# Sample tile's closing gate and embedding step (pg, pe, output store) packed into the four 32-column groups of the PE array

A Trainium2 kernel in raw Bass, reviewed for correctness before it was run.

## The reference

~~~python
import math
import jax, jax.numpy as jnp
from jax import lax
import numpy as np
D_MODEL = 1024
BATCH = 1
SEQ = 512
DEPTH = 1
DEC_BATCH = 8
DEC_SEQ = 1
PAST_LEN = 4096
PAGE_SIZE = 128
PLE_DIM = 256
A_WIDTH = D_MODEL
A_GROUPS = 8
A_GROUP_DIM = A_WIDTH // A_GROUPS
A_CHUNK = 128
GLA_HEADS = 4
GLA_DK = D_MODEL // 2 // GLA_HEADS
GLA_DV = D_MODEL // GLA_HEADS
GLA_RANK = 16
GLA_TAU = 16.0
GLA_CHUNK = 16
PEER_HEADS = 8
PEER_NKEYS = 128
PEER_N = PEER_NKEYS * PEER_NKEYS
PEER_DKEY = 256
PEER_TOPK = 16
PEER_BLOCK = 128
DEEPNORM_ALPHA = (2.0 * DEPTH) ** 0.25
DEEPNORM_BETA = (8.0 * DEPTH) ** -0.25
LN_EPS = 1e-5
IN_SIZES = (A_WIDTH, A_WIDTH, GLA_HEADS * GLA_DK, GLA_HEADS * GLA_DK, GLA_HEADS * GLA_DV, GLA_HEADS * GLA_DV, GLA_RANK, D_MODEL, D_MODEL)
IN_COLS = sum(IN_SIZES)
kernel_name = 'hybrid_gmlp_gla_peer_decoder_step'
def _layernorm(x, g, b):
    xf = x.astype(jnp.float32)
    mu = jnp.mean(xf, axis=-1, keepdims=True)
    var = jnp.mean(jnp.square(xf - mu), axis=-1, keepdims=True)
    return ((xf - mu) * lax.rsqrt(var + LN_EPS) * g + b).astype(x.dtype)
def _chunk_spatial_gate(u, v, w_s, b_s):
    bsz, L, _ = v.shape
    c = min(L, A_CHUNK)
    n = L // c
    mask = jnp.tril(jnp.ones((c, c), dtype=bool))
    w = jnp.where(mask, w_s[:, :c, :c], 0)
    vc = v.reshape(bsz, n, c, A_GROUPS, A_GROUP_DIM)
    z = jnp.einsum('gts,bnsgd->bntgd', w, vc) + b_s[:, :c].T[:, :, None]
    return u * z.reshape(bsz, L, A_WIDTH)
def _gla_chunk(S, qkvg):
    q, k, v, g = qkvg
    c = q.shape[1]
    b = jnp.cumsum(g, axis=1)
    o_inter = jnp.einsum('bthk,bhkv->bthv', q * jnp.exp(b), S)
    mask = jnp.tril(jnp.ones((c, c), dtype=bool))[None, :, :, None, None]
    diff = b[:, :, None] - b[:, None, :]
    decay = jnp.where(mask, jnp.exp(jnp.minimum(diff, 0.0)), 0.0)
    att = jnp.einsum('bthk,bshk,btshk->bhts', q, k, decay)
    o = o_inter + jnp.einsum('bhts,bshv->bthv', att, v)
    b_last = b[:, -1]
    S_new = jnp.exp(b_last)[..., None] * S + jnp.einsum('bshk,bshv->bhkv', k * jnp.exp(b_last[:, None] - b), v)
    return S_new, o
def _gla(q, k, v, g, S0):
    bsz, L = q.shape[:2]
    c = math.gcd(L, GLA_CHUNK)
    n = L // c
    def to_chunks(t):
        return jnp.moveaxis(t.reshape(bsz, n, c, *t.shape[2:]), 1, 0)
    S_fin, o = lax.scan(_gla_chunk, S0, (to_chunks(q), to_chunks(k), to_chunks(v), to_chunks(g)))
    o = jnp.moveaxis(o, 0, 1).reshape(bsz, L, GLA_HEADS, GLA_DV)
    return o, S_fin
def _peer(x, w_q, keys, u_tab, v_tab):
    bsz, L, d = x.shape
    T = bsz * L
    blk = math.gcd(T, PEER_BLOCK)
    half = PEER_DKEY // 2
    keys_f = keys.astype(jnp.float32)
    def block(xb):
        q = (xb @ w_q).reshape(blk, PEER_HEADS, 2, half).astype(jnp.float32)
        mu = jnp.mean(q, axis=-1, keepdims=True)
        q = (q - mu) * lax.rsqrt(jnp.mean(jnp.square(q - mu), axis=-1, keepdims=True) + LN_EPS)
        s = jnp.einsum('thpd,hpnd->thpn', q, keys_f)
        s1, i1 = lax.top_k(s[:, :, 0], PEER_TOPK)
        s2, i2 = lax.top_k(s[:, :, 1], PEER_TOPK)
        cand = (s1[..., :, None] + s2[..., None, :]).reshape(blk, PEER_HEADS, PEER_TOPK * PEER_TOPK)
        sc, ci = lax.top_k(cand, PEER_TOPK)
        e1 = jnp.take_along_axis(i1, ci // PEER_TOPK, axis=-1)
        e2 = jnp.take_along_axis(i2, ci % PEER_TOPK, axis=-1)
        idx = e1 * PEER_NKEYS + e2
        gate = jax.nn.softmax(sc, axis=-1)
        h = jax.nn.gelu(jnp.einsum('thkd,td->thk', u_tab[idx], xb).astype(jnp.float32))
        w = (gate * h).astype(xb.dtype)
        return jnp.einsum('thk,thkd->td', w, v_tab[idx])
    y = lax.map(block, x.reshape(T // blk, blk, d))
    return y.reshape(bsz, L, d)
def _layer(x, p, S0, w_in, w_s, b_s, ln_v_g, ln_v_b, w_gk, b_gk, gla_norm_g, w_br_a, w_br_b, w_o,
           ln1_g, ln1_b, peer_wq, peer_keys, peer_u, peer_v, ln2_g, ln2_b, w_pe, w_pg):
    bsz, L, _ = x.shape
    proj = x @ w_in
    splits = np.cumsum(IN_SIZES)[:-1].tolist()
    ua, va, q, k, v, r, gk_low, g_a, g_b = jnp.split(proj, splits, axis=-1)
    va_n = _layernorm(jax.nn.gelu(va), ln_v_g, ln_v_b)
    y_a = _chunk_spatial_gate(jax.nn.gelu(ua), va_n, w_s, b_s)
    qf = q.reshape(bsz, L, GLA_HEADS, GLA_DK).astype(jnp.float32) * (GLA_DK ** -0.5)
    kf = k.reshape(bsz, L, GLA_HEADS, GLA_DK).astype(jnp.float32)
    vf = v.reshape(bsz, L, GLA_HEADS, GLA_DV).astype(jnp.float32)
    log_a = jax.nn.log_sigmoid((gk_low @ w_gk + b_gk).astype(jnp.float32)).reshape(bsz, L, GLA_HEADS, GLA_DK) / GLA_TAU
    o, S_new = _gla(qf, kf, vf, log_a, S0.astype(jnp.float32))
    o = o * lax.rsqrt(jnp.mean(jnp.square(o), axis=-1, keepdims=True) + LN_EPS) * gla_norm_g.astype(jnp.float32)
    y_b = jax.nn.silu(r) * o.reshape(bsz, L, GLA_HEADS * GLA_DV).astype(x.dtype)
    m = jax.nn.sigmoid(g_a) * (y_a @ w_br_a) + jax.nn.sigmoid(g_b) * (y_b @ w_br_b)
    x1 = _layernorm(DEEPNORM_ALPHA * x + m @ w_o, ln1_g, ln1_b)
    x2 = _layernorm(DEEPNORM_ALPHA * x1 + _peer(x1, peer_wq, peer_keys, peer_u, peer_v), ln2_g, ln2_b)
    x3 = x2 + (p @ w_pe) * jax.nn.sigmoid(x2 @ w_pg)
    c = min(L, A_CHUNK)
    return x3, S_new, va_n[:, L - c:]
def setup_inputs(seed: int = 0) -> dict:
    key = jax.random.key(seed)
    ks = jax.random.split(key, 32)
    def nrm(k, shape, scale):
        return jax.random.normal(k, shape, jnp.float32) * scale
    return {
        'x_prompt': nrm(ks[0], (BATCH, SEQ, D_MODEL), 1.0),
        'x_sample': nrm(ks[1], (DEC_BATCH, DEC_SEQ, D_MODEL), 1.0),
        'state_gla': nrm(ks[2], (DEPTH, DEC_BATCH, GLA_HEADS, GLA_DK, GLA_DV), 0.5),
        'p_prompt': nrm(ks[3], (DEPTH, BATCH, SEQ, PLE_DIM), 1.0),
        'p_sample': nrm(ks[4], (DEPTH, DEC_BATCH, DEC_SEQ, PLE_DIM), 1.0),
        'w_in': nrm(ks[5], (DEPTH, D_MODEL, IN_COLS), D_MODEL ** -0.5),
        'w_s': nrm(ks[6], (DEPTH, A_GROUPS, A_CHUNK, A_CHUNK), A_CHUNK ** -0.5),
        'b_s': 1.0 + nrm(ks[7], (DEPTH, A_GROUPS, A_CHUNK), 0.1),
        'ln_v_g': 1.0 + nrm(ks[8], (DEPTH, A_WIDTH), 0.05),
        'ln_v_b': nrm(ks[9], (DEPTH, A_WIDTH), 0.02),
        'w_gk': nrm(ks[10], (DEPTH, GLA_RANK, GLA_HEADS * GLA_DK), GLA_RANK ** -0.5),
        'b_gk': nrm(ks[11], (DEPTH, GLA_HEADS * GLA_DK), 0.1),
        'gla_norm_g': 1.0 + nrm(ks[12], (DEPTH, GLA_DV), 0.05),
        'w_br_a': nrm(ks[13], (DEPTH, A_WIDTH, D_MODEL), A_WIDTH ** -0.5),
        'w_br_b': nrm(ks[14], (DEPTH, GLA_HEADS * GLA_DV, D_MODEL), (GLA_HEADS * GLA_DV) ** -0.5),
        'w_o': nrm(ks[15], (DEPTH, D_MODEL, D_MODEL), DEEPNORM_BETA * D_MODEL ** -0.5),
        'ln1_g': 1.0 + nrm(ks[16], (DEPTH, D_MODEL), 0.05),
        'ln1_b': nrm(ks[17], (DEPTH, D_MODEL), 0.02),
        'peer_wq': nrm(ks[18], (DEPTH, D_MODEL, PEER_HEADS * PEER_DKEY), D_MODEL ** -0.5),
        'peer_keys': nrm(ks[19], (DEPTH, PEER_HEADS, 2, PEER_NKEYS, PEER_DKEY // 2), (PEER_DKEY // 2) ** -0.5),
        'peer_u': nrm(ks[20], (DEPTH, PEER_N, D_MODEL), D_MODEL ** -0.5),
        'peer_v': nrm(ks[21], (DEPTH, PEER_N, D_MODEL), DEEPNORM_BETA),
        'ln2_g': 1.0 + nrm(ks[22], (DEPTH, D_MODEL), 0.05),
        'ln2_b': nrm(ks[23], (DEPTH, D_MODEL), 0.02),
        'w_pe': nrm(ks[24], (DEPTH, PLE_DIM, D_MODEL), PLE_DIM ** -0.5),
        'w_pg': nrm(ks[25], (DEPTH, D_MODEL, D_MODEL), D_MODEL ** -0.5),
    }
def reference(x_prompt, x_sample, state_gla, p_prompt, p_sample, w_in, w_s, b_s, ln_v_g, ln_v_b, w_gk, b_gk,
              gla_norm_g, w_br_a, w_br_b, w_o, ln1_g, ln1_b, peer_wq, peer_keys, peer_u, peer_v, ln2_g, ln2_b,
              w_pe, w_pg):
    yp, ys = x_prompt, x_sample
    gla_p, gla_s, cv_p, cv_s = [], [], [], []
    for i in range(DEPTH):
        params = (w_in[i], w_s[i], b_s[i], ln_v_g[i], ln_v_b[i], w_gk[i], b_gk[i], gla_norm_g[i], w_br_a[i],
                  w_br_b[i], w_o[i], ln1_g[i], ln1_b[i], peer_wq[i], peer_keys[i], peer_u[i], peer_v[i],
                  ln2_g[i], ln2_b[i], w_pe[i], w_pg[i])
        s0_prompt = jnp.zeros((x_prompt.shape[0], GLA_HEADS, GLA_DK, GLA_DV), jnp.float32)
        yp, sp, vp = _layer(yp, p_prompt[i], s0_prompt, *params)
        ys, ss, vs = _layer(ys, p_sample[i], state_gla[i], *params)
        gla_p.append(sp)
        gla_s.append(ss)
        cv_p.append(vp)
        cv_s.append(vs)
    return (yp, ys, jnp.stack(gla_p), jnp.stack(gla_s), jnp.stack(cv_p), jnp.stack(cv_s))
_drawn_inputs = setup_inputs
def setup_inputs(seed=0):
    import zlib
    import numpy as np
    out = dict(_drawn_inputs(seed))
    spreads = {}
    factors = {'ln_v_b': 2.857, 'ln2_b': 3.224}
    for name, (base, spread) in spreads.items():
        noise = np.random.default_rng([zlib.crc32(name.encode()), seed]).standard_normal(out[name].shape)
        drawn = base * np.exp(spread * noise) if base else spread * noise
        out[name] = __import__('jax').numpy.asarray(drawn.astype(out[name].dtype))
    for name, factor in factors.items():
        out[name] = (out[name] * factor).astype(out[name].dtype)
    return out
~~~

## The kernel before

This version passed the check below.

Parts that the change does not touch are left out, as marked.

~~~python
import math
from contextlib import ExitStack
import concourse.bass as bass
from concourse import mybir
F32 = mybir.dt.float32
U32 = mybir.dt.uint32
ALU = mybir.AluOpType
ACT = mybir.ActivationFunctionType
AX = mybir.AxisListType
D = 1024
T, S = 512, 8
N = T + S
NT = T // 128
KC = D // 128
G = 8
H, DK, DV, RANK = 4, 128, 256, 16
PH, NK, TOPK = 8, 128, 16
SLOTS = PH * TOPK
EPS = 1e-5
ALPHA = 2.0 ** 0.25
TAU = 16.0
NEG = -3.0e38
BC = 256
BLOCKS = [f"{name}{i}" for name, width in (("q", H * DK), ("k", H * DK), ("v", D), ("va", D), ("ua", D), ("r", D),
                                           ("ga", D), ("gb", D), ("bra", D), ("brb", D)) for i in range(width // BC)]
TILES = ((0, 1), (2, 3, NT))
NG = (256, 256 + S)
CW = 256 + S
RING = 4
ROUTE_PARTS = 7
AHEAD = 4
ITERS = NT * PH
UB, VB = 6, 8
LAG = 4
LATE, END = 15, ITERS - 1
FIRST_SUMS = {(1, 3): 0, (1, 6): 4, (1, 10): 8, (1, 15): 12}
FIRST_V = {(0, k + 2): k for k in range(VB)} | {(1, k + 1): k for k in range(VB, 12)} | {(1, k + 2): k for k in (12, 13)} | {
    (2, k - 14): k for k in (14, 15)}
X2_OF_FIRST = 2 * PH
PAIR = 2 * TOPK
SAMPLE_ROUTES_AT = 19
SAMPLE_DOTS_AT, SAMPLE_SUMS_AT = 26, 28
REST_AT = {0: 18, 1: 20, 2: 27, NT: 30}
def group(j):
    return 0 if j < 2 else 1
def rows(j):
    return 128 if j < NT else S
def cols(j):
    return slice(128 * j, 128 * j + rows(j))
def local(j):
# ... lines 51 to 111 left out
        return {"low": 1.5, "decay": 1.0, "wo": 3.8, "wq": 3.8, "att": 1.2, "o": 1.6, "kv": 1.0, "ot": 1.0, "z": 2.0,
                "outer": 1.4, "os": 3.2, "sk": 1.0, "t1": 1.0, "t2": 1.0, "normv": 0.9, "norm1": 0.9}.get(e[2], 3.6)
    return 1.0
def spread_over(events, first, last):
    table, total, run = {}, sum(cost(e) for e in events), 0.0
    start = first[0] * TOPK + first[1]
    n = last[0] * TOPK + last[1] - start + 1
    for e in events:
        at = start + min(int(run / total * n), n - 1)
        table.setdefault(divmod(at, TOPK), []).append(e)
        run += cost(e)
    return table
def turn(g, name, j):
    return [("job", g, name, half, j) for half in range(2)]
def rest(j):
    return turn(1, "t2", j) + [("job", 1, w, s, j) for s in range(4) for w in ("pg", "pe")]
def choice(j, h):
    parts = [("route", j, h, part) for part in range(ROUTE_PARTS)]
    return parts[:2] + [("q turn", j, h), ("scores", j, h)] + parts[2:]
DENSE = [(2, 6), (NT, 0), (2, 7), (NT, 1), (3, 0), (3, 1), (3, 2)]
def choices_at():
    table = {}
    def put(events, step, slots):
        for e, k in zip(events, slots):
            table.setdefault(divmod(TOPK * step + k, TOPK), []).append(e)
    for r in range(1, ITERS):
        if divmod(r, PH) in DENSE:
            continue
        if r == 1:
            put(choice(0, 1)[6:], -1, (1, 3, 5))
        elif r == 2:
# ... lines 143 to 224 left out
PLAN = plan()
JOB = {e: n for n, e in enumerate(e for e in PLAN if e[0] == "job")}
ON_DVE = ("kv", "ot", "outer", "brb", "z", "bra", "wo", "pe", "row", "ssum")
ACT_DONE = {e: n + 1 for n, e in enumerate(e for e in JOB if e[2] not in ON_DVE)}
DVE_DONE = {e: n + 1 for n, e in enumerate(e for e in JOB if e[2] in ON_DVE)}
JOB_AT = list(JOB)
BANKS = 3
FIRST = 32 - S
HELD_BLOCKS = [("wo", i, half) for i in range(2) for half in range(2)] + [("wq", 0, 0), ("wq", 0, 1), ("wq", 1, 0), ("wq", 3, 1)]
HELD_FROM = {("job", 0, "va", i, 1): i for i in range(4)}
# ... lines 235 to 237 left out
    order = [(name, 2 if name in ("q", "k") else 4) for name in names]
    out = [(g, name, i) for name, n in order for i in ((2, 3, 0, 1) if name == "gb" else range(n))]
    if g:
        out += [(g, "wo", i, half) for i in range(2) for half in range(2)]
    return out + [(g, "wq", i, half) for i in range(PH // 2) for half in range(2) if g or ("wq", i, half) not in HELD_BLOCKS]
STREAM = stream_of(0) + stream_of(1)
AT = {b: s for s, b in enumerate(STREAM)}
HELD = {b: n for n, b in enumerate(HELD_BLOCKS)}
def last_job(b):
    return max(n for e, n in JOB.items() if e[1:3] == b[:2] and e[3] // (2 if b[1] in ("wo", "wq") else 1) == b[2])
def numbers(keys):
    return {k: n for n, k in enumerate(keys)}
ROUTE = numbers(e[1:3] for e in PLAN if e[0] == "route" and e[3] == 0)
LN = numbers(e[:2] for e in PLAN if e[0] in ("vln", "x1", "x2") and e[2] == 0)
X2 = numbers(e[1] for e in PLAN if e[0] == "x2" and e[2] == 0)
REST = numbers(e[4] for e in PLAN if e[0] == "job" and e[2:4] == ("pg", 3))
PT_IN = {j: 16 * (REST[j] + 1) for j in REST}
U_SAMPLE, V_SAMPLE = (SAMPLE_DOTS_AT + 1) * TOPK, (SAMPLE_SUMS_AT - 1) * TOPK
def u_number(n, k):
    before = k // 2 + 1 if n == SAMPLE_DOTS_AT + 1 else S if n > SAMPLE_DOTS_AT else 0
    return n * TOPK + k + before
def u_sample(b):
    return U_SAMPLE + 3 * b
def v_number(n, k):
    before = 4 * (1 + k // 8) if n == SAMPLE_SUMS_AT - 1 else S if n >= SAMPLE_SUMS_AT else 0
    return n * TOPK + k + before
def v_sample(b):
    return V_SAMPLE + b % 4 + 12 * (b // 4)
def places(first, total, more, until={}):
    free, out, uses, holder = list(range(first)), [], {}, {}
    for m in range(total):
# ... lines 269 to 274 left out
U_LATE, V_LATE, V_END = u_number(LATE + 1, 0), v_number(LATE - 1, 0), v_number(END - 1, 4)
EARLY_FROM, EARLY_TO = u_number(1, 3), u_number(5, 0)
EARLY = [UB + 2, UB + 3]
U_PLACE = places(UB, u_number(ITERS - 1, TOPK - 1) + 1, {EARLY_FROM: EARLY, U_LATE: [UB, UB + 1]},
                 {slot: EARLY_TO for slot in EARLY})
U_LAST = sorted((m, slot) for slot, m in {p[0]: m for m, p in enumerate(U_PLACE)}.items() if slot not in EARLY)
V_PLACE = places(VB, v_number(ITERS - 1, TOPK - 1) + 1,
# ... lines 282 to 284 left out
def decoder_step(nc, x_all, x_t, state, p_t, w_blk, w_gkl, w_gk, b_gk, ws_t, ws0, b_s, lnv_g, lnv_b, gn_g,
                 w_o, ln1_g, ln1_b, w_q, keys_t, u_tab, v_tab, ln2_g, ln2_b, w_pe, w_pg,
                 y_all, st_p, st_s, cv_p, cv_s):
    with ExitStack() as ctx:
        def sem(name):
            return ctx.enter_context(nc.semaphore(name))
        def tensor(name, shape, dt=F32):
            return ctx.enter_context(nc.sbuf_tensor(name, shape, dt))
        WORDS = 51944
# ... lines 294 to 309 left out
        TW = KC * CW
        O_RING = room(RING * 2048)
# ... lines 312 to 316 left out
        O_LNA = room(2 * D)
        lna_g, lna_b = at(O_LNA, D), at(O_LNA + D, D)
        ln2g, ln2b = lna_g, lna_b
        O_WS = place[0]
# ... lines 321 to 327 left out
        O_HELD = place[0] - 4 * 2048
        held_wide = [at(O_HELD + 2048 * i, KC // 2, 512) for i in range(4)]
        assert 4 * 2048 <= VB * D
        O_PAD = place[0]
        wpadV = [take(PAIR, 32) for _ in range(2)]
        Q = [take(PH, 256) for _ in range(2)]
# ... lines 334 to 337 left out
        O_X, O_QK, O_R = room(TW), room(TW), room(TW)
# ... lines 339 to 341 left out
        O_L = room(2592)
# ... lines 343 to 398 left out
        Y = ctx.enter_context(nc.psum_tensor("Y", [128, 2, 512], F32))
        PJ = ctx.enter_context(nc.psum_tensor("PJ", [128, BANKS, 512], F32))
        R = ctx.enter_context(nc.psum_tensor("R", [128, 512], F32))
        XD = ctx.enter_context(nc.psum_tensor("XD", [128, 1024], F32))
# ... lines 403 to 429 left out
        def _(sp):
            def load_block(s):
                b = STREAM[s]
                if s >= RING:
                    sp.wait_ge(pj_done, last_job(STREAM[s - RING]) + 1)
                if b[1] == "wo":
                    sp.dma_start(ring_wide[s % RING], w_o[b[2]][:, 4 * b[3]:4 * b[3] + 4, :]).then_inc(blk_in[s % RING], 16)
# ... lines 437 to 446 left out
            def load_p(j):
                if j == NT:
                    sp.dma_start(p_read[:, :, 0:S], p_t[:, :, cols(j)]).then_inc(pt_in, 16)
                    return
                sp.dma_start(p_read, p_t[:, :, cols(j)]).then_inc(pt_in, 16)
            sp.dma_start(gl, w_gkl).then_inc(gl_in, 16)
            for i in range(KC // 2):
# ... lines 454 to 466 left out
            for j in range(2):
                sp.dma_start(x1[:, j, :], x_all[cols(j), :]).then_inc(xr_in[j], 16)
            sp.dma_start(keysT, keys_t).then_inc(keys_in, 16)
            both = {}
# ... lines 471 to 473 left out
            for e in PLAN:
                if e in HELD_FROM:
                    m = HELD_FROM[e]
                    name, i, half = HELD_BLOCKS[m]
                    if m >= 5:
                        sp.wait_ge(pj_done, JOB[e] + 1)
                    src = (w_o if name == "wo" else w_q)[i]
                    sp.dma_start(held_wide[m], src[:, 4 * half:4 * half + 4, :]).then_inc(held_in[m], 16)
                if e[0] == "job":
# ... lines 483 to 485 left out
                    if e == ("job", 0, "wq", 1, 1):
                        sp.wait_ge(pj_done, JOB[e] + 1)
                        sp.dma_start(xT, x_t[:, :, 256:N]).then_inc(x2_in, 16)
                    if e == ("job", 1, "wq", PH - 1, NT):
                        sp.wait_ge(x1_ok, NT + 1)
                        load_rows(ln2_g, ln2_b, ln2_in)
                        sp.wait_ge(pj_done, JOB[e] + 1)
                        for i in range(2):
                            sp.dma_start(wpg[i], w_pg[i]).then_inc(wpg_in, 16)
                        sp.dma_start(wpe, w_pe).then_inc(wpe_in, 16)
                        load_p(rest_order[0])
                    if e[2:] == ("z", 1, NT):
                        sp.wait_ge(pj_done, JOB[e] + 1)
                        sp.wait_ge(cv_out, 32)
                        for j in TILES[1]:
                            sp.dma_start(x1[0:rows(j), j, :], x_all[cols(j), :]).then_inc(xr_in[j], 16)
                    if e[2:] == ("kv", 1, NT - 1):
                        sp.wait_ge(s_ok, 2 * NT)
                        sp.dma_start(st_p, Sst).then_inc(stp_out, 16)
                    if e[2] == "sk":
                        sp.wait_ge(pj_done, JOB["job", 1, "ot", 1, NT - 1] + 1)
                        sp.dma_start(S0[0], state[0]).then_inc(s0_in[0], 16)
                        sp.wait_ge(u_used, EARLY_TO)
                        sp.dma_start(S0[1], state[1]).then_inc(s0_in[1], 16)
                    if e[2] == "os":
                        h = e[3]
                        sp.wait_ge(s0_new, S * (h + 1))
                        sp.wait_ge(pj_done, JOB[e] + 1)
                        sp.dma_start(st_s[h], S0[h % 2]).then_inc(s0_out[h % 2], 16)
                    if e[2] == "outer" and e[4] == 3 and 1 <= e[3] < H - 1:
                        h = e[3] + 1
                        sp.wait_ge(s0_out[h % 2], 16 * (h // 2))
                        sp.dma_start(S0[h % 2], state[h]).then_inc(s0_in[h % 2], 16)
                    if e[2:] == ("ot", 1, NT):
                        sp.wait_ge(s0_out[1], 16 * (H // 2))
                        load_rows(lnv_g, lnv_b, lnv_in)
                    if e[2:4] == ("pe", 3):
                        j = e[4]
                        i = REST[j]
                        if i + 1 < len(rest_order):
                            sp.wait_ge(pt_ok, i + 1)
                            load_p(rest_order[i + 1])
                        sp.wait_ge(x3_ok, 4 * (i + 1))
                        if j == NT:
                            sp.dma_start(y_all[cols(j), :], x1[0:S, j, :]).then_inc(y_out, 16)
                        else:
                            natural_order = y_all[cols(j), :].rearrange("(j c i) d -> c j i d", j=4, c=4)
                            for c in range(4):
                                sp.dma_start(natural_order[c], x1[32 * c:32 * c + 32, j, :]).then_inc(y_out, 16)
                elif e[0] == "gate" and e[1] % 2:
                    half = slice(512 * (e[1] // 2), 512 * (e[1] // 2) + 512)
                    sp.wait_ge(x3_ok, 4 * REST[NT - 1] + e[1] + 1)
                    natural_order = y_all[cols(NT - 1), half].rearrange("(j c i) d -> c j i d", j=4, c=4)
                    for c in range(4):
                        sp.dma_start(natural_order[c], x1[32 * c:32 * c + 32, NT - 1, half]).then_inc(y_out, 16)
                elif e[0] == "vln" and e[2] == 1:
                    j = e[1]
                    if j >= 3:
                        sp.wait_ge(vn_ok, j + 1)
                        sp.dma_start(cv_p if j == 3 else cv_s, values(j)[0:rows(j)]).then_inc(cv_out, 16)
                    if j == 1:
                        sp.wait_ge(vn_ok, j + 1)
                        sp.dma_start(lna_g, ln1_g.partition_broadcast(128)).then_inc(ln1_in, 16)
                        sp.dma_start(lna_b, ln1_b.partition_broadcast(128)).then_inc(ln1_in, 16)
                    if j == NT:
                        sp.wait_ge(vn_ok, j + 1)
                        load_rows(ln1_g, ln1_b, ln1_in)
            sp.wait_ge(stp_out, 16)
            sp.wait_ge(cv_out, 32)
            for i in range(2):
                sp.wait_ge(s0_out[i], 16 * (H // 2))
            sp.wait_ge(y_out, 16 * (4 * NT + 5))
        @block.gpsimd
        def _(pool):
            pool.memset(ident[:, :], 0.0).then_inc(pool_chain, 1)
            pool.memset(mask, 1.0).then_inc(pool_chain, 1)
            pool.memset(ones, 1.0).then_inc(const_ok, 1)
            pool.memset(qpad[:, :, :], 0.0).then_inc(const_ok, 1)
            pool.iota(iotau[:, :], pattern=[[1, TOPK]], base=0, channel_multiplier=0).then_inc(pool_chain, 1)
            pool.wait_ge(pool_chain, 3)
            pool.tensor_copy(iota16[:, :], iotau[:, :]).then_inc(const_ok, 1)
            pool.affine_select(out=ident[:, :], in_=ident[:, :], compare_op=ALU.not_equal, fill=1.0, base=0,
                               pattern=[[-1, 128]], channel_multiplier=1).then_inc(const_ok, 1)
            pool.affine_select(out=mask, in_=mask, compare_op=ALU.is_ge, fill=0.0, base=0,
                               pattern=[[1, 128]], channel_multiplier=-1).then_inc(const_ok, 1)
            def gather_u(m, rows_of):
                slot, _, held_by = U_PLACE[m]
# ... lines 573 to 586 left out
            for n in range(-1, ITERS + 2):
                if n == 0:
                    pool.wait_ge(pj_done, JOB["job", 0, "wo", 3, 1] + 1)
                if n == 1:
                    pool.wait_ge(pj_done, JOB["job", 0, "wq", 1, 1] + 1)
                    for pad in wpadV:
                        pool.memset(pad, 0.0).then_inc(clear_ok, 1)
# ... lines 594 to 597 left out
                if n == LATE:
                    pool.wait_ge(pj_done, JOB["job", 1, "bra", 3, 1] + 1)
                    pool.wait_ge(stp_out, 16)
                for k in range(TOPK if n <= ITERS else LAG):
# ... lines 602 to 617 left out
        def _(act):
# ... lines 619 to 623 left out
            def evacuate(e):
                _, g, name, i, c = e if len(e) == 5 else (*e, None)
                ng = NG[g]
                src = PJ[:, JOB[e] % BANKS, :]
                act.wait_ge(pj_done, JOB[e] + 1)
                if name == "low":
                    act.activation(gkl[:, 0:ng], src[0:RANK, 0:ng], ACT.Copy).then_inc(pj_act, 1)
# ... lines 631 to 666 left out
                elif name == "o":
                    act.wait_ge(qk_ok, 2 * g + 2)
                    head_outputs(c, 2 * i, 2, 128, src)
                elif name == "sk":
                    act.activation(knatS, src[0:S, :].rearrange("p (a b) -> p a b", a=H), ACT.Copy).then_inc(pj_act, 1)
                elif name == "os":
                    head_outputs(NT, i, 1, S, src)
                elif name in ("normv", "norm1", "norm2"):
                    dst = (lna_g, lna_b)[i][:, 512 * c:512 * c + 512]
                    act.activation(dst, src, ACT.Copy).then_inc(pj_act, 1)
                elif name in ("t1", "t2"):
                    p = rows(c)
                    dst = x1T[:, 4 * i:4 * i + 4, local(c)] if name == "t1" else x2T[:, 4 * i:4 * i + 4, 0:p]
                    act.activation(dst, src.rearrange("p (a b) -> p a b", a=4)[:, :, 0:p], ACT.Copy).then_inc(pj_act, 1)
                else:
                    p = rows(c)
                    act.wait_ge(x3_ok, 4 * REST[c])
                    act.activation(sg[0:p, 256 * i:256 * i + 256], src[0:p, 0:256], ACT.Sigmoid).then_inc(pj_act, 1)
            def soft_logs(g):
                act.wait_ge(pj_act, ACT_DONE["job", g, "decay", H - 1])
                tmp, src = rT[:, 0:H, 0:NG[g]], logT[:, :, 0:NG[g]]
                link(act.activation(tmp, src, ACT.Abs))
                link(act.activation(tmp, tmp, ACT.Exp, scale=-1.0))
                act.activation(tmp, tmp, ACT.Ln, bias=1.0).then_inc(soft_part, 1)
            def decays(j):
                g = group(j)
                if j == TILES[g][0]:
                    act.wait_ge(mid_ok, g + 1)
                    f = slice(2 * g, 2 * g + 2 + g)
                    act.activation(fac[:, f, :], fac[:, f, :], ACT.Exp, scale=1.0 / TAU).then_inc(fac_ok, 1)
                if j == NT:
# ... lines 698 to 739 left out
            def spread(m):
                act.wait_ge(w_ok, m + 1)
                if m >= 2:
                    act.wait_ge(v_used, v_number(2 * m - 3, TOPK - 1) + 1)
                act.wait_ge(clear_ok, 2)
                for j in range(4):
                    b = slice(32 * j, 32 * j + 32)
                    dst = wpadV[m % 2].rearrange("p a b -> p (a b)").rearrange("p (c x) -> p c x", c=4)
                    last = act.activation(dst[b, :, 8 * j:8 * j + 33 * 7 + 1:33],
                                          wT[b, m % 2, :].rearrange("p (c i) -> p c i", c=4), ACT.Copy)
                last.then_inc(wpv_ok, 1)
            def order(j):
                p, i = rows(j), REST[j]
                act.wait_ge(pt_in, PT_IN[j])
                if i:
                    act.wait_ge(pj_done, JOB["job", 1, "pe", 3, list(REST)[i - 1]] + 1)
                if j == NT:
                    act.activation(pT[:, :, 0:p], p_read[:, :, 0:p], ACT.Copy).then_inc(pt_ok, 1)
                    return
                for c in range(2):
                    last = act.activation(pT[:, c, :].rearrange("p (b j i) -> p b j i", b=4, j=4),
                                          p_read[:, c, :].rearrange("p (j b i) -> p b j i", j=4, b=4), ACT.Copy)
                last.then_inc(pt_ok, 1)
            act.wait_ge(small_in, 32)
            for e in PLAN:
                what, args = e[0], e[1:]
                if what == "job":
                    if e in ACT_DONE:
                        evacuate(e)
                elif what == "soft":
                    soft_logs(*args)
# ... lines 771 to 799 left out
        def _(v):
# ... lines 801 to 808 left out
            v.tensor_scalar(aP.rearrange("p (c j i) -> p c j i", c=4, j=4),
                            ident[:, :].rearrange("p (j c i) -> p c j i", c=4, j=4), ALPHA, None, ALU.mult).then_inc(ap_ok, 1)
            def constants():
                v.wait_ge(ws_in, 16)
# ... lines 813 to 841 left out
            def decayed(j):
# ... lines 843 to 845 left out
                if j == TILES[1][0]:
# ... lines 847 to 850 left out
                    v.sem_inc(ent_ok, 1)
                v.wait_ge(pj_act, ACT_DONE["job", g, "k", 1, 1])
                v.wait_ge(e_ok, j + 1)
                count(v.tensor_tensor(qkT[:, 0:H, local(j)], qkT[:, 0:H, local(j)], Ep, ALU.mult))
                link(v.tensor_tensor(qkT[:, H:2 * H, local(j)], qkT[:, H:2 * H, local(j)], Em, ALU.mult))
                v.sem_inc(qk_ok, 1)
            def output_norm(j):
                p = rows(j)
                v.wait_ge(pj_act, ACT_DONE["job", group(j), "o", 1, j] if j < NT else ACT_DONE["job", 1, "os", H - 1, NT])
                v.tensor_scalar(ss[0:p, j % 2, :], ss[0:p, j % 2, :], 1.0 / DV, EPS, ALU.mult, ALU.add).then_inc(ms_ok, 1)
                v.wait_ge(sdo_ok, j + 1)
# ... lines 862 to 876 left out
            def layernorm(what, j, part):
# ... lines 878 to 907 left out
                if what == "x2":
                    for q in (slice(0, 512), slice(512, D)):
# ... lines 910 to 912 left out
                        v.scalar_tensor_tensor(out=t[:, q], in0=t[:, q], scalar=rs[i][0:p, 0:1], in1=shift[0:p, q],
                                               op0=ALU.mult, op1=ALU.add).then_inc(x2_ok, 1)
                    return
                link(v.scalar_tensor_tensor(out=t, in0=t, scalar=mv[i][0:p, 0:1], in1=gain[0:p], op0=ALU.subtract,
                                            op1=ALU.mult))
                v.scalar_tensor_tensor(out=t, in0=t, scalar=rs[i][0:p, 0:1], in1=shift[0:p], op0=ALU.mult,
                                       op1=ALU.add).then_inc(done, 1)
            def combine(e):
                _, g, name, i, c = e
                src, n = PJ[:, JOB[e] % BANKS, :], DVE_DONE[e]
                v.wait_ge(pj_done, JOB[e] + 1)
                if name == "kv":
                    h0 = 2 * i
                    v.wait_ge(fac_ok, g + 1)
                    kv = src.rearrange("p (a b) -> p a b", a=2)
                    if c:
                        v.tensor_tensor(Sst[:, h0:h0 + 2, :], kv, Sst[:, h0:h0 + 2, :], ALU.add).then_inc(pj_dve, 1)
                        v.wait_ge(pj_dve, n)
                        kv = Sst[:, h0:h0 + 2, :]
                    count(v.tensor_scalar(Sst[:, h0, :], kv[:, 0, :], fac[:, c, h0:h0 + 1], None, ALU.mult))
# ... lines 933 to 935 left out
                    else:
                        last.then_inc(pj_dve, 1)
                        v.wait_ge(pj_dve, n)
                        v.wait_ge(dve_chain, chain[0])
                    v.sem_inc(s_ok, 1)
                    return
                if name == "ot":
                    p = rows(c)
                    v.wait_ge(pj_act, ACT_DONE["job", g, "r", 3, 1])
                    t = src.rearrange("p (a b) -> p a b", a=4)
                    for q in range(2):
# ... lines 947 to 949 left out
                        if q == 0:
                            count(last)
                    last.then_inc(pj_dve, 1)
                    v.wait_ge(dve_chain, chain[0])
                    return
                if name == "outer":
                    v.wait_ge(s0_in[i % 2], 16 * (i // 2 + 1))
                    s0 = S0[i % 2]
                    for b in (2 * c, 2 * c + 1):
                        last = v.scalar_tensor_tensor(out=s0[:, b, :], in0=s0[:, b, :], scalar=egT[:, i, b:b + 1],
                                                      in1=src[:, b % 2 * DV:(b % 2 + 1) * DV], op0=ALU.mult, op1=ALU.add)
                        if b % 2 == 0:
                            last.then_inc(s0_new, 1)
                    last.then_inc(pj_dve, 1)
                    v.wait_ge(pj_dve, n)
                    v.sem_inc(s0_new, 1)
                    return
                if name == "z":
                    p = rows(c)
                    v.wait_ge(pj_act, ACT_DONE["job", g, "ua", 3, 1])
                    t = uaT[:, 4 * i:4 * i + 4, local(c)]
                    z = src[:, 0:4 * p].rearrange("p (a b) -> p a b", a=4)
                    if g == 0:
                        z_b = z_bias[:, 4 * i:4 * i + 4, :]
                        v.wait_ge(zb_in, 16)
                        link(v.tensor_tensor(z, z, z_b, ALU.add))
                    v.tensor_tensor(t, t, z, ALU.mult).then_inc(pj_dve, 1)
                    return
                if name == "row":
# ... lines 979 to 982 left out
                    v.tensor_tensor_reduce(out=t, in0=t, in1=src, scale=1.0, scalar=0.0, op0=ALU.mult, op1=ALU.add,
                                           accum_out=hS2[:, c, i:i + 1]).then_inc(pj_dve, 1)
                    if c:
                        v.wait_ge(pj_dve, n)
                        v.sem_inc(u_used, 1)
                    if (i, c) == (S - 1, 1):
                        v.tensor_tensor(hS, hS2[:, 0, :], hS2[:, 1, :], ALU.add).then_inc(hs_ok, 1)
                    return
                if name == "ssum":
                    t = x1[0:S, NT, 512 * i:512 * i + 512]
                    if c:
                        v.wait_ge(pj_dve, DVE_DONE["job", 1, "ssum", i, 0])
                    v.scalar_tensor_tensor(out=t, in0=t, scalar=1.0 if c else ALPHA, in1=src[0:S, :], op0=ALU.mult,
                                           op1=ALU.add).then_inc(pj_dve, 1)
                    return
                if name == "brb":
                    v.wait_ge(pj_act, ACT_DONE["job", g, "gb", i, c])
                    t = gbT[:, 2 * i + c, 0:NG[g]]
                    v.tensor_tensor(t, t, src[:, 0:NG[g]], ALU.mult).then_inc(pj_dve, 1)
                elif name == "bra":
                    v.wait_ge(pj_act, ACT_DONE["job", g, "ga", i, c])
                    t, b = gaT[:, 2 * i + c, 0:NG[g]], gbT[:, 2 * i + c, 0:NG[g]]
                    v.tensor_tensor(t, t, src[:, 0:NG[g]], ALU.mult).then_inc(pj_dve, 1)
                    v.wait_ge(pj_dve, n)
                    v.tensor_tensor(t, t, b, ALU.add).then_inc(m_ok, 1)
                elif name == "wo":
                    p = rows(c)
                    v.wait_ge(xr_in[c], 16)
                    t = x1[0:p, c, 256 * i:256 * i + 256]
                    v.scalar_tensor_tensor(out=t, in0=t, scalar=ALPHA, in1=src[0:p, 0:256], op0=ALU.mult,
                                           op1=ALU.add).then_inc(pj_dve, 1)
                else:
                    p = rows(c)
                    v.wait_ge(pj_act, ACT_DONE["job", g, "pg", i, c])
                    s, t = sg[0:p, 256 * i:256 * i + 256], x1[0:p, c, 256 * i:256 * i + 256]
                    v.tensor_tensor(s, s, src[0:p, 0:256], ALU.mult).then_inc(pj_dve, 1)
                    v.wait_ge(pj_dve, n)
                    v.tensor_tensor(t, t, s, ALU.add).then_inc(x3_ok, 1)
            def top16(vals16, inds16, src):
                link(v.max(vals16[:, 0:8], src))
                link(v.max_index(inds16[:, 0:8], vals16[:, 0:8], src))
                link(v.match_replace(src, vals16[:, 0:8], src, NEG))
                link(v.max(vals16[:, 8:16], src))
                link(v.max_index(inds16[:, 8:16], vals16[:, 8:16], src))
            def route(j, h, part):
                p, r, q = 128, ROUTE[j, h], q_of(j, h)
                if part == 0:
                    if r:
                        v.wait_ge(qn_ok, 2 * r)
                    last = h if j < NT else 4 * h + 3
                    v.wait_ge(pj_act, ACT_DONE["job", group(j), "wq", last, j])
                    count(v.bn_stats(bnR[0:p, 0, :], q[0:p, 0:128]))
                    link(v.bn_stats(bnR[0:p, 1, :], q[0:p, 128:256]))
                    count(v.bn_aggr(mvR[0:p, 0, :], bnR[0:p, 0, :]))
                    link(v.bn_aggr(mvR[0:p, 1, :], bnR[0:p, 1, :]))
                    v.tensor_scalar(mvR[0:p, :, 1:2], mvR[0:p, :, 1:2], EPS, None, ALU.add).then_inc(varr_ok, 1)
                elif part == 1:
                    v.wait_ge(sdr_ok, r + 1)
# ... lines 1041 to 1082 left out
            def dot(n, k):
# ... lines 1084 to 1090 left out
                v.tensor_tensor_reduce(out=t, in0=t, in1=XD[:, :], scale=1.0, scalar=0.0, op0=ALU.mult,
                                       op1=ALU.add, accum_out=hraw[:, n % 2, k:k + 1]).then_inc(u_used, 1)
                if k == TOPK - 1:
                    v.wait_ge(u_used, m + 1)
# ... lines 1095 to 1103 left out
            for e in PLAN:
                what, args = e[0], e[1:]
                if what == "job":
                    if e in DVE_DONE and e[2] not in ("row", "pe") and e[1:3] != (1, "wo"):
                        combine(e)
                    if e[2] == "att":
                        v.wait_ge(pj_done, JOB[e] + 1)
                        v.tensor_tensor(attS, PJ[:, JOB[e] % BANKS, 0:256].rearrange("p (a b) -> p a b", a=2),
                                        mask.unsqueeze(1).broadcast_to([128, 2, 128]), ALU.mult).then_inc(att_ok, 1)
# ... lines 1113 to 1128 left out
                elif what == "gate":
                    i = args[0]
                    q = slice(256 * i, 256 * i + 256)
                    v.wait_ge(em_ok, 1)
                    v.wait_ge(pj_act, ACT_DONE["job", 1, "pg", i, NT - 1])
                    link(v.tensor_tensor(sg[:, q], sg[:, q], XD[:, q], ALU.mult))
                    v.tensor_tensor(x1[:, NT - 1, q], x1[:, NT - 1, q], sg[:, q], ALU.add).then_inc(x3_ok, 1)
                elif what == "y":
                    j = args[0]
                    v.wait_ge(y_done, j + 1)
                    v.tensor_copy(x1[:, j, :].rearrange("p (a b) -> p a b", a=2), Y[:, :, :]).then_inc(y_read, 1)
                elif what == "route":
                    route(*args)
# ... lines 1142 to 1158 left out
        def _(pe):
# ... lines 1160 to 1167 left out
            def job(e):
# ... lines 1169 to 1171 left out
                if n >= BANKS:
                    if JOB_AT[n - BANKS] in ACT_DONE:
                        pe.wait_ge(pj_act, ACT_DONE[JOB_AT[n - BANKS]])
                    else:
                        pe.wait_ge(pj_dve, DVE_DONE[JOB_AT[n - BANKS]])
                if e == ("job", 1, "q", 0, 0):
                    pe.wait_ge(x2_in, 16)
# ... lines 1179 to 1184 left out
                elif name == "decay":
                    pe.wait_ge(pj_act, ACT_DONE["job", g, "low", 0])
                    pe.wait_ge(small_in, 32)
                    last = mm(out[:, 0:ng], wgk[:, i * DK:(i + 1) * DK], gkl[:, 0:ng], start=True, stop=True)
# ... lines 1189 to 1192 left out
                elif name in ("wo", "wq"):
                    p = rows(c)
                    if name == "wo":
                        pe.wait_ge(m_ok, KC * (g + 1))
                    else:
                        pe.wait_ge(pj_act, ACT_DONE["job", g, "t1", 1, c])
                    src, sample_q = gaT if name == "wo" else x1T, (name, c) == ("wq", NT)
                    if sample_q:
                        out = out[i % 4 * 32:i % 4 * 32 + 32]
                    for k in range(KC):
                        if k % 4 == 0 and g == 0 and (name, i // 2, k // 4) in HELD:
                            w = held_wide[held_block(name, i // 2, k // 4)]
                        elif k % 4 == 0:
                            w = ring_wide[block_of(g, name, i // 2, k // 4)]
                        columns_of = slice(CW - 32, CW) if sample_q else local(c)
                        last = mm(out[0:32 if sample_q else p, 0:256], src[:, k, columns_of], w[:, k % 4, i % 2 * 256:i % 2 * 256 + 256],
                                  start=k == 0, stop=k == KC - 1)
                elif name == "pg":
                    p = rows(c)
                    pe.wait_ge(pj_act, ACT_DONE["job", g, "t2", 1, c])
                    pe.wait_ge(wpg_in, 32)
                    for k in range(KC):
                        last = mm(out[0:p, 0:256], x2T[:, k, 0:p], wpg[i // 2][:, k, i % 2 * 256:i % 2 * 256 + 256],
                                  start=k == 0, stop=k == KC - 1)
                elif name == "pe":
                    p = rows(c)
                    pe.wait_ge(wpe_in, 16)
                    pe.wait_ge(pt_ok, REST[c] + 1)
                    for k in range(2):
                        last = mm(out[0:p, 0:256], pT[:, k, 0:p], wpe[:, k, 256 * i:256 * i + 256], start=k == 0, stop=k == 1)
                elif name == "att":
                    pe.wait_ge(qk_ok, c + 1)
                    for a in range(2):
                        h = 2 * i + a
                        mm(out[:, a * 128:(a + 1) * 128], qkT[:, H + h, local(c)], qkT[:, h, local(c)], start=True, stop=True)
                    for a in range(2):
                        last = nc.tensor.transpose(out[:, 256 + a * 128:384 + a * 128], qkT[:, H + 2 * i + a, local(c)],
                                                   ident[:, :])
                elif name == "o":
                    pe.wait_ge(att_ok, 2 * c + i + 1)
                    pe.wait_ge(pj_act, ACT_DONE["job", g, "v", 3, c])
                    if c:
                        pe.wait_ge(s_ok, 2 * (c - 1) + i + 1)
                    if c == TILES[1][0]:
# ... lines 1237 to 1243 left out
                elif name == "kv":
                    pe.wait_ge(pj_act, ACT_DONE["job", g, "att", i, c])
                    for a in range(2):
                        h = 2 * i + a
# ... lines 1248 to 1307 left out
                else:
                    src = {"bra": uaT, "brb": rT}.get(name, xT)
                    if name == "bra":
                        pe.wait_ge(pj_dve, DVE_DONE["job", g, "z", 1, TILES[g][-1]])
                    elif name == "brb":
                        pe.wait_ge(pj_dve, DVE_DONE["job", g, "ot", 1, TILES[g][-1]])
                    w = ring[block_of(g, name, i)]
                    for k in range(KC):
                        last = mm(out[:, 0:ng], w[:, k, 128 * c:128 * c + 128], src[:, k, 0:ng], start=k == 0,
                                  stop=k == KC - 1)
                last.then_inc(pj_done, 1)
                if name == "ssum" and i:
                    pe.wait_ge(pj_done, n + 1)
                    pe.sem_inc(v_used, 4)
            def turn_queries(j, h):
# ... lines 1323 to 1387 left out
def kernel(**inputs):
# ... lines 1389 to 1436 left out
    for name, t in ins.items():
        arrays[f"in_{name}"] = np.ascontiguousarray(t)
        aps.append(nc.dram_tensor(f"in_{name}", t.shape, F32, kind="ExternalInput").ap())
    for name, shape in outs.items():
        aps.append(nc.dram_tensor(f"out_{name}", shape, F32, kind="ExternalOutput").ap())
# ... lines 1442 to 1449 left out
~~~

## The change

The eight sample tokens used to go through the closing gate `x3 = x2 + (p @ w_pe) * sigmoid(x2 @ w_pg)` as four narrow quarter-width job pairs that each filled only eight PSUM partitions. The change does all four 256-column quarters in one `pg` job and one `pe` job, placing quarter q on partitions 32q to 32q+31. An identity matmul brings x2 into the same layout in the second half of the `pe` bank, so one sigmoid, one multiply and one add finish the tile. Four small DMAs then write the quarters to their columns of `y_all`.

~~~diff
--- before.py
+++ after.py
@@ -123,9 +123,11 @@
     return table
 def turn(g, name, j):
     return [("job", g, name, half, j) for half in range(2)]
 def rest(j):
-    return turn(1, "t2", j) + [("job", 1, w, s, j) for s in range(4) for w in ("pg", "pe")]
+    return turn(1, "t2", j) + [("job", 1, w, s, j) for s in range(last_rest(j) + 1) for w in ("pg", "pe")]
+def last_rest(j):
+    return 3 if j < NT else 0
 def choice(j, h):
     parts = [("route", j, h, part) for part in range(ROUTE_PARTS)]
     return parts[:2] + [("q turn", j, h), ("scores", j, h)] + parts[2:]
 DENSE = [(2, 6), (NT, 0), (2, 7), (NT, 1), (3, 0), (3, 1), (3, 2)]
@@ -249,9 +251,9 @@
     return {k: n for n, k in enumerate(keys)}
 ROUTE = numbers(e[1:3] for e in PLAN if e[0] == "route" and e[3] == 0)
 LN = numbers(e[:2] for e in PLAN if e[0] in ("vln", "x1", "x2") and e[2] == 0)
 X2 = numbers(e[1] for e in PLAN if e[0] == "x2" and e[2] == 0)
-REST = numbers(e[4] for e in PLAN if e[0] == "job" and e[2:4] == ("pg", 3))
+REST = numbers(e[4] for e in PLAN if e[0] == "job" and e[2:4] == ("pg", 0))
 PT_IN = {j: 16 * (REST[j] + 1) for j in REST}
 U_SAMPLE, V_SAMPLE = (SAMPLE_DOTS_AT + 1) * TOPK, (SAMPLE_SUMS_AT - 1) * TOPK
 def u_number(n, k):
     before = k // 2 + 1 if n == SAMPLE_DOTS_AT + 1 else S if n > SAMPLE_DOTS_AT else 0
@@ -518,17 +520,19 @@
                         sp.dma_start(S0[h % 2], state[h]).then_inc(s0_in[h % 2], 16)
                     if e[2:] == ("ot", 1, NT):
                         sp.wait_ge(s0_out[1], 16 * (H // 2))
                         load_rows(lnv_g, lnv_b, lnv_in)
-                    if e[2:4] == ("pe", 3):
+                    if e[2] == "pe" and e[3] == last_rest(e[4]):
                         j = e[4]
                         i = REST[j]
                         if i + 1 < len(rest_order):
                             sp.wait_ge(pt_ok, i + 1)
                             load_p(rest_order[i + 1])
                         sp.wait_ge(x3_ok, 4 * (i + 1))
                         if j == NT:
-                            sp.dma_start(y_all[cols(j), :], x1[0:S, j, :]).then_inc(y_out, 16)
+                            for c in range(4):
+                                sp.dma_start(y_all[cols(j), 256 * c:256 * c + 256], x1[32 * c:32 * c + S, j, 0:256]).then_inc(
+                                    y_out, 16)
                         else:
                             natural_order = y_all[cols(j), :].rearrange("(j c i) d -> c j i d", j=4, c=4)
                             for c in range(4):
                                 sp.dma_start(natural_order[c], x1[32 * c:32 * c + 32, j, :]).then_inc(y_out, 16)
@@ -553,9 +557,9 @@
             sp.wait_ge(stp_out, 16)
             sp.wait_ge(cv_out, 32)
             for i in range(2):
                 sp.wait_ge(s0_out[i], 16 * (H // 2))
-            sp.wait_ge(y_out, 16 * (4 * NT + 5))
+            sp.wait_ge(y_out, 16 * (4 * NT + 8))
         @block.gpsimd
         def _(pool):
             pool.memset(ident[:, :], 0.0).then_inc(pool_chain, 1)
             pool.memset(mask, 1.0).then_inc(pool_chain, 1)
@@ -678,9 +682,9 @@
                     p = rows(c)
                     dst = x1T[:, 4 * i:4 * i + 4, local(c)] if name == "t1" else x2T[:, 4 * i:4 * i + 4, 0:p]
                     act.activation(dst, src.rearrange("p (a b) -> p a b", a=4)[:, :, 0:p], ACT.Copy).then_inc(pj_act, 1)
                 else:
-                    p = rows(c)
+                    p = 128
                     act.wait_ge(x3_ok, 4 * REST[c])
                     act.activation(sg[0:p, 256 * i:256 * i + 256], src[0:p, 0:256], ACT.Sigmoid).then_inc(pj_act, 1)
             def soft_logs(g):
                 act.wait_ge(pj_act, ACT_DONE["job", g, "decay", H - 1])
@@ -751,9 +755,9 @@
             def order(j):
                 p, i = rows(j), REST[j]
                 act.wait_ge(pt_in, PT_IN[j])
                 if i:
-                    act.wait_ge(pj_done, JOB["job", 1, "pe", 3, list(REST)[i - 1]] + 1)
+                    act.wait_ge(pj_done, JOB["job", 1, "pe", last_rest(list(REST)[i - 1]), list(REST)[i - 1]] + 1)
                 if j == NT:
                     act.activation(pT[:, :, 0:p], p_read[:, :, 0:p], ACT.Copy).then_inc(pt_ok, 1)
                     return
                 for c in range(2):
@@ -1010,8 +1014,15 @@
                     v.wait_ge(xr_in[c], 16)
                     t = x1[0:p, c, 256 * i:256 * i + 256]
                     v.scalar_tensor_tensor(out=t, in0=t, scalar=ALPHA, in1=src[0:p, 0:256], op0=ALU.mult,
                                            op1=ALU.add).then_inc(pj_dve, 1)
+                elif c == NT:
+                    v.wait_ge(pj_act, ACT_DONE["job", g, "pg", i, c])
+                    s = sg[:, 0:256]
+                    link(v.tensor_tensor(s, s, src[:, 0:256], ALU.mult))
+                    v.tensor_tensor(x1[:, c, 0:256], s, src[:, 256:512], ALU.add).then_inc(pj_dve, 1)
+                    v.wait_ge(pj_dve, n)
+                    v.sem_inc(x3_ok, 4)
                 else:
                     p = rows(c)
                     v.wait_ge(pj_act, ACT_DONE["job", g, "pg", i, c])
                     s, t = sg[0:p, 256 * i:256 * i + 256], x1[0:p, c, 256 * i:256 * i + 256]
@@ -1210,15 +1221,32 @@
                 elif name == "pg":
                     p = rows(c)
                     pe.wait_ge(pj_act, ACT_DONE["job", g, "t2", 1, c])
                     pe.wait_ge(wpg_in, 32)
+                    if c == NT:
+                        for k in range(KC):
+                            for q in range(4):
+                                last = mm(out[32 * q:32 * q + 32, 0:256], x2T[:, k, 0:32],
+                                          wpg[q // 2][:, k, q % 2 * 256:q % 2 * 256 + 256], start=k == 0, stop=k == KC - 1)
+                        last.then_inc(pj_done, 1)
+                        return
                     for k in range(KC):
                         last = mm(out[0:p, 0:256], x2T[:, k, 0:p], wpg[i // 2][:, k, i % 2 * 256:i % 2 * 256 + 256],
                                   start=k == 0, stop=k == KC - 1)
                 elif name == "pe":
                     p = rows(c)
                     pe.wait_ge(wpe_in, 16)
                     pe.wait_ge(pt_ok, REST[c] + 1)
+                    if c == NT:
+                        for k in range(2):
+                            for q in range(4):
+                                mm(out[32 * q:32 * q + 32, 0:256], pT[:, k, 0:32], wpe[:, k, 256 * q:256 * q + 256],
+                                   start=k == 0, stop=k == 1)
+                        for q in range(4):
+                            last = mm(out[32 * q:32 * q + 32, 256:512], ident[0:S, 0:32], x1[0:S, NT, 256 * q:256 * q + 256],
+                                      start=True, stop=True)
+                        last.then_inc(pj_done, 1)
+                        return
                     for k in range(2):
                         last = mm(out[0:p, 0:256], pT[:, k, 0:p], wpe[:, k, 256 * i:256 * i + 256], start=k == 0, stop=k == 1)
                 elif name == "att":
                     pe.wait_ge(qk_ok, c + 1)
~~~

## The check

The check is the build for the chip, then a run in the instruction-level simulator with its race detector on. The run must end, and the outputs must be finite and agree with the reference within bounds. The ways it can end:

A. it passes
B. a data race: two accesses to the same memory (SBUF, PSUM or DRAM) that nothing orders, a PSUM bank conflict among them
C. a semaphore race: a wait that different increments can meet, or an increment or clear that is not ordered with a wait and can change what the wait sees
D. deadlock or hang: instructions wait on each other for ever, whether the build finds the cycle, the simulator stops, or the run times out
E. NaN or inf turns up in an output or on the way
F. wrong values: finite, but they differ from the reference by more than the check allows
G. a read of memory that was never written or still holds another tile's data, or an access out of bounds
H. the build refuses the kernel: no space, an operand or instruction that the hardware rules do not allow, or a check of the builder such as low-precision accumulation
I. the chip stops the program with an error

## The review, before the run

**Plan and numbering.** `rest(NT)` shrinks from eight gate jobs to two. `JOB`, `ACT_DONE`, `DVE_DONE` and the bank `JOB[e] % BANKS` are all rebuilt from `PLAN`, so they follow. `REST` is now keyed on `("pg", 0)`, which every tile still has. The start steps 18, 20, 27 and 30 give 0, 1, 2, NT, with tile 3 last. The three visible uses of "quarter 3 is last" (`REST`, the SP branch and `order`) are converted. For tile 3, `order` waits on `JOB["job", 1, "pe", 0, NT]`, which exists.

**x3_ok.** Tiles 0 to 2 add 4 × 1 each, giving 12. NT adds `v.sem_inc(x3_ok, 4)`, giving 16. SP waits for `4 * (3 + 1)` = 16, ACT's tile 3 `pg` waits for 16, and the gate store waits for 16 + 2 and 16 + 4. The increment of 4 cannot pass an unfinished tile 2 add. DVE first waits on ACT's NT `pg`, and that evacuation waited on `x3_ok` ≥ 12.

**y_out.** There are 12 DMAs for tiles 0 to 2, 4 for NT and 8 for tile 3, which makes 24. The final wait is 16 × (16 + 8), so it matches.

**pj_done, pj_act, pj_dve.** Both early returns in `job` are preceded by `last.then_inc(pj_done, 1)`, and the skipped tail concerns only `ssum`. The DVE branch puts its single `pj_dve` increment on the add. That add is the last reader of the bank (`src[:, 256:512]`), so PE cannot reuse the bank too early. `link` orders the in-place multiply before the add.

**PSUM accumulation.** In `pg`, four groups are open at once in one bank, with q inside k. They lie in four different quadrants. The Trainium skill's PSUM page says that a start clears bits per bank and 32-partition quadrant, so the groups do not disturb each other. In `pe`, columns 0:256 are finished before the identity matmuls start on 256:512. Those later starts clear bits, not data, and nothing accumulates onto the first half again. All 128 partitions of both halves are written, so the full-height reads by ACT and DVE see no unwritten rows. Each DVE instruction has only one PSUM input.

**Stale columns.** `x2T[:, k, 0:32]` and `pT[:, k, 0:32]` hold sample data in columns 0 to 7. Columns 8 to 31 are left from tile 2, which filled all 128, so they are written and finite. They only reach rows 32q+8 to 32q+31, which are never stored. Tile 3's `t2` evacuation waits for a later PE job, and `order(3)` waits for the NT `pe` job, so neither overwrites an operand in use.

**Identity copy.** `ident[0:S, 0:32]` has K = 8 and M = 32. Row m < 8 gives x2[m] and the other rows give 0. Only initialised partitions 0:8 of `x1` are read. PE is already past `x2` through `t2`. DVE overwrites quarter 0 only after `pj_done`.

**Layout.** Weight slices use `q // 2`, `q % 2 * 256` and `256 * q`, matching the old `i`. The store pairs `x1[32 * c:32 * c + S, j, 0:256]` with columns `256 * c`. Column tiles at 0, 32, 64 and 96 were already used by `sample_q`.

**sg.** All 128 partitions of columns 0:256 are now written by the sigmoid (`p = 128`), after `x3_ok` ≥ 12. Tile 3 overwrites `sg` only after 16.

**Least trust.** `x1[:, c, 0:256]` now writes partitions 8 to 127 of the NT slot, which were idle in the visible code. The arena is nearly full, so an alias in the omitted allocation would hurt. The visible `x1` uses treat the slot as an ordinary 128-partition one, and most small early tensors are dead by step 30. The omitted part of `plan()` and the deferred DVE combine of `pe` could also still assume quarter 3. The shown waits need `order` before the second quarter, so a trigger on quarter 3 there is unlikely.

Chances: A 83%, B 4%, C 1%, D 4%, E 1%, F 3%, G 2%, H 2%, I 0%.

Forecast: A.

## The result

The version passed the check. It also gave the right result on a Trainium2 chip.

## Which parts matter

Each of these was run through the same check:

- the change without its part at lines 530 to 557 (from `sp.dma_start(y_all[cols(j), :], x1[0:S, j, :]).then_inc(y_out, 16)`) of the kernel before: gave wrong values ("output 0 (1, 512, 1024): relative error 1.312e-06 (under 2e-2 is asked for); farthest at (0, 322, 854): 5.837752342224121 for 5.83776330947876 / output 1 (8, 1, 1024): relative error 4.100e-01 (under 2e-2 is asked for); farthest at (6, 0, 560): 1.4542971849441528 for -1.4930305480957031 / output 2 (1, 1, 4, 128, 256): relative error 5.617e-06 (under 2e-2 is asked for); farthest at (0, 0, 1, 97, 89): 14.271583557128906 for 14.271764755249023")
- the change without its part at lines 1214 to 1221 (from `for k in range(KC):`) of the kernel before: gave wrong values ("output 0 (1, 512, 1024): relative error 1.312e-06 (under 2e-2 is asked for); farthest at (0, 322, 854): 5.837752342224121 for 5.83776330947876 / output 1 (8, 1, 1024): relative error 1.335e+00 (under 2e-2 is asked for); farthest at (3, 0, 988): -5.589090347290039 for 1.779846429824829 / output 2 (1, 1, 4, 128, 256): relative error 5.617e-06 (under 2e-2 is asked for); farthest at (0, 0, 1, 97, 89): 14.271583557128906 for 14.271764755249023")

## Why

The version passes because producer, sigmoid, combine and store all changed to the same packed layout, and every count follows the shorter plan.

**PE packing.** Quarter q of `pg` goes to `out[32 * q:32 * q + 32, 0:256]`, with q inside k, so four accumulation groups are open in one bank. The Trainium skill's PSUM page says a first matmul clears the written bits over its bank and only the 32-partition quadrants it writes, and that groups in different quadrants are independent. Four groups at different columns of one quadrant, interleaved in this way, would have lost partial sums (not run). In `pe`, the identity matmuls start only after both k steps on columns 0:256 are done. Their starts clear bits and not data.

The run without the part at lines 1214 to 1221 returns PE to narrow jobs while DVE still reads whole quadrants and `src[:, 256:512]`. Of the three outputs in the message, only output 1 went wrong, with relative error 1.335e+00 and the farthest element at column 988, in quarter 3. The values were finite and nothing complained of unwritten PSUM. By reading, the unfilled parts held data of earlier jobs in that bank.

**The store.** Rows 32c to 32c+7 of `x1[..., 0:256]` go to columns `256 * c:256 * c + 256`. Without the part at lines 530 to 557, the old store sends `x1[0:S, j, :]`. Quarter 0 of that is the new result, while columns 256 to 1023 still hold x2. Output 1 then had error 4.100e-01, farthest at column 560, in quarter 2. The old wait of `4 * NT + 5` = 21 DMAs fits that form: 12 + 1 + 8. The new form is 12 + 4 + 8 = 24, and `4 * NT + 8` is 24.

**The sigmoid's height.** `p = 128` makes ACT write all of `sg[:, 0:256]`. With `rows(c)` = 8, rows 32 and up would keep tile 2's products and quarters 1 to 3 would be wrong (not run). The overwrite waits for `4 * REST[c]` = 12, which is the end of tile 2's adds.

**x3_ok.** Three tiles give 12, and `v.sem_inc(x3_ok, 4)` brings it to 16, which both SP and tile 3's `pg` evacuation need. The line before it, `v.wait_ge(pj_dve, n)`, holds the increment until the add has completed. With an increment of 1, ACT would wait at 13. The gate adds that could raise the count stand behind ACT's `pg` evacuations of tile 3, so the kernel would hang (not run).

**Operands and stale columns.** The matmuls read 32 columns of `x2T` and `pT`, of which 8 belong to the sample tile. By the visible writes, the other 24 are tile 2's. They reach only rows 32q+8 to 32q+31, which the store skips. The identity copy reads `x1[0:S, NT, ...]` before DVE overwrites quarter 0. That write comes after the combine's `v.wait_ge(pj_done, JOB[e] + 1)`, and the matmuls raise `pj_done` only at the end of the job.

**Bank reuse.** DVE's `pj_dve` increment sits on the add, the last read of the `pe` bank. On the preceding multiply it would not have covered that add (not run).

**Not settled.** The two runs remove whole parts, so they show that the PE side and the store side each have to match the rest. They do not test the single waits. That partitions 8 to 127 of the NT slot alias nothing live rests on the pass itself, since most of the allocation is left out.

## On a chip

The simulator's pass leaves open whether silicon keeps four open accumulation groups apart by quadrant, and whether semaphore timing there exposes a missing order. The Trainium skill's PSUM page reports the first as measured on trn2. This version also gave the right result on a Trainium2 chip, which answers both for the runs made but not for every timing.

## The review in hindsight

The forecast was right. The deciding step was the PSUM paragraph: four open groups "lie in four different quadrants", and the later `pe` starts "clear bits, not data". Beside it stood the closed counts: `x3_ok` at 12 + 4 = 16 and `y_out` at 24 DMAs.

The layout line, pairing `x1[32 * c:32 * c + S, j, 0:256]` with columns `256 * c`, was borne out by the run with the old store, where output 1 alone of the three printed went wrong. The place given the least trust, partitions 8 to 127 of the NT slot, caused no fault in the check or on the chip.

One point was left implicit. `v.sem_inc(x3_ok, 4)` is a separate instruction, and it is the `v.wait_ge(pj_dve, n)` before it that makes it stand for a finished add. The review argued only that the increment could not pass tile 2's adds.

## What to carry to other kernels

When narrow jobs are packed into partition groups, follow the new layout through every consumer: the height of the activation, the combine, and the rows and columns of the store. The runs with one side left in the old layout gave finite wrong values in output 1, alone of the three outputs printed, with no complaint about memory. Put groups that are open at once in one PSUM bank into different 32-partition quadrants. Then recount every semaphore whose number of increments per tile changed, the final wait on the output DMAs included.
